# A change to a kernel

A Trainium2 kernel in Tile. Each change is traced through the code before it is run; then its result is given, and at the end why.

## The inputs

From the reference program:

~~~python
D_MODEL = 1024
BATCH = 1
SEQ = 512
DEPTH = 1
D_PLE = 256
HEAD_DIM = 64
ROPE_DIM = HEAD_DIM // 4
ROPE_THETA = 500000.0
N_HEADS_A = 8
N_HEADS_B = 8
WIDTH_A = N_HEADS_A * HEAD_DIM
WIDTH_B = N_HEADS_B * HEAD_DIM
N_IDX_HEADS = 8
IDX_DIM = 64
TOPK_MAX = 256
Q_BLOCK = 128
EPS = 1e-6
NEG = -1e30
SPLITS = (WIDTH_A, HEAD_DIM, HEAD_DIM, WIDTH_A,
          N_IDX_HEADS * IDX_DIM, IDX_DIM, N_IDX_HEADS,
          WIDTH_B, WIDTH_B, WIDTH_B, N_HEADS_B, WIDTH_B)
D_IN = sum(SPLITS)
DEPTH_2 = 2
GRID_W = 64
CTX_LEN = 256
D_MIX = D_MODEL
BRANCH_W = D_MIX // 2
A_HEADS = 8
A_QK = BRANCH_W // (2 * A_HEADS)
A_V = 2 * A_QK
CONV_W = 3
C_HEADS = 8
C_HEAD_DIM = BRANCH_W // C_HEADS
NA_KH = 8
NA_KW = 16
D_GROUPS = 8
D_GROUP_W = BRANCH_W // D_GROUPS
ROPE_BASE = 10000.0
N_EVEN = (DEPTH_2 + 1) // 2
N_ODD = DEPTH_2 // 2
EVEN_IN = 8 * BRANCH_W
ODD_IN = 6 * BRANCH_W
_drawn_inputs = setup_inputs
def setup_inputs(seed=0):
    out = dict(first_inputs(seed))
    for name, value in second_inputs(seed + 1).items():
        if name != "x":
            out[name + "_2"] = value
    return out
def setup_inputs(seed=0):
    import zlib
    import numpy as np
    out = dict(_drawn_inputs(seed))
    spreads = {}
    factors = {'g_post': 13.034,
     'g_ple': 17.108,
     'lam_a_2': 64.0,
     'subln_a_2': 34.301,
     'rpb_c_2': 38.17,
     'b_mod_2': 7.485,
     'norm_pre_2': 2.787,
     'norm_post_2': 3.896}
    for name, (base, spread) in spreads.items():
        noise = np.random.default_rng([zlib.crc32(name.encode()), seed]).standard_normal(out[name].shape)
        drawn = base * np.exp(spread * noise) if base else spread * noise
        out[name] = __import__('jax').numpy.asarray(drawn.astype(out[name].dtype))
    for name, factor in factors.items():
        out[name] = (out[name] * factor).astype(out[name].dtype)
    return out
~~~

## The kernel

This version passes the check below. Parts that the changes do not touch are left out, as marked.

~~~python
import math
from contextlib import ExitStack
import numpy as np
import concourse.bass as bass
import concourse.bacc as bacc
import concourse.tile as tile
from concourse import mybir
from concourse.bass_utils import run_bass_kernel_spmd
F32 = mybir.dt.float32
F32R = mybir.dt.float32r
BF16 = mybir.dt.bfloat16
AF = mybir.ActivationFunctionType
ALU = mybir.AluOpType
AX = mybir.AxisListType
PSUM = bass.MemoryType.PSUM
T = 512
L = 256
# ... lines 18 to 20 left out
FILL = -3.0e38
# ... lines 22 to 79 left out
def host_arrays(I):
# ... lines 81 to 87 left out
    A["ctx"] = f(I["ctx_2"].reshape(L, D))
# ... lines 89 to 107 left out
    A["ident"] = np.eye(128, dtype=np.float32)
    A["cosA"], A["sinA"] = rope_tables()
    return A
class Filler:
    def __init__(self):
        self.q, self.done, self.cost = [], set(), 0
    def add(self, name, gen, cost):
        self.q.append((name, gen, cost))
        self.cost += cost
    def step(self):
        name, gen, cost = self.q[0]
        c = next(gen, None)
        if c is None:
            self.q.pop(0)
            self.done.add(name)
            return 0
        self.cost -= c
        return c
    def pull(self, ns):
        while ns > 0 and self.q:
            ns -= self.step()
    def need(self, name):
        while name not in self.done:
            self.step()
    def drain(self):
        while self.q:
            self.step()
def run(gen):
    for _ in gen:
        pass
class Kernel:
    def __init__(self, tc, nc, A, es):
# ... lines 140 to 143 left out
        P = lambda name, bufs=1, **kw: es.enter_context(tc.tile_pool(name=name, bufs=bufs, **kw))
        self.cst = P("cst")
        self.wpool = P("wpool", 2)
        self.a8 = P("a8", 6)
        self.pacc = P("pacc", 2, space=PSUM)
        self.ptp = P("ptp", 2, space=PSUM)
        self.sm = P("sm", 4)
        nc = self.nc
        self.ident = self.cst.tile([128, 128], F32, name="ident")
        nc.sync.dma_start(self.ident, A["ident"])
# ... lines 154 to 157 left out
    def open_x(self):
        self.xpool_es = ExitStack()
        self.xpool = self.xpool_es.enter_context(
            self.tc.tile_pool(name="xpool", bufs=4, side="right", reuse_waits="tile"))
# ... lines 162 to 164 left out
    def unit(self, pieces, kts, by_k=False):
        nc = self.nc
        n = sum(ap.shape[1] for ap in pieces)
        raw = self.wpool.tile([128, kts, n], F32, tag="raw", name="raw")
        o = 0
        for ap in pieces:
            c = ap.shape[1]
# ... lines 172 to 174 left out
        for i in range(kts * n // 1024 if by_k else n // 128):
            if by_k:
                step = 1024 // n
                src = raw[:, step * i:step * i + step]
            else:
                src = raw[:, :, 128 * i:128 * i + 128]
            hi = self.wpool.tile(list(src.shape), F32R, tag="whi", name="whi", bufs=self.wbufs)
            lo = self.wpool.tile(list(src.shape), F32R, tag="wlo", name="wlo", bufs=self.wbufs)
            nc.scalar.activation(hi, src, AF.Copy)
            self.lo_engine().tensor_tensor(lo, src, hi.bitcast(F32), op=ALU.subtract)
            parts.append((hi, lo))
# ... lines 186 to 190 left out
    def steps_t(self, ps, w, c0, kts, acts, t0, n):
        hi, lo = w[c0 // 128]
        mm = self.nc.tensor.matmul
        for k in range(kts):
# ... lines 195 to 198 left out
            if k % 2:
                yield 6 * n / 2.4
    def steps_n(self, ps, w, c0, n, kts, acts, t0):
        mm = self.nc.tensor.matmul
        per = kts // len(w)
        for k in range(kts):
# ... lines 205 to 210 left out
            if k % 2:
                yield 6 * n / 2.4
    def acc(self, name="acc"):
        return self.pacc.tile([128, 512], F32, tag="acc", name=name)
    def tp(self, name="tp"):
        return self.ptp.tile([128, 512], F32, tag="tp", name=name)
    def small(self, shape, name):
        return self.sm.tile(shape, F32, tag=name, name=name)
    def rstd(self, ss, width, scale=1.0, post=None, name="r"):
        nc = self.nc
        n = ss.shape[1]
        v = self.small([128, n], name + "v")
        nc.gpsimd.tensor_scalar(v, ss, scale / width, EPS, op0=ALU.mult, op1=ALU.add)
        r = self.small([128, n], name + "r")
        nc.gpsimd.tensor_tensor(r, v, self.mhalf[:, 0:n], op=ALU.pow)
        if post is not None:
            r2 = self.small([128, n], name + "p")
            nc.gpsimd.tensor_scalar(r2, r, post, None, op0=ALU.mult)
            r = r2
        return r
    def split_bank(self, hi, lo, src, scale=None):
        nc = self.nc
        if scale is None:
            nc.scalar.activation(hi, src, AF.Copy)
            nc.vector.tensor_tensor(lo, src, hi.bitcast(F32), op=ALU.subtract)
        else:
            nc.scalar.activation(hi, src, AF.Copy, scale=scale)
            nc.vector.scalar_tensor_tensor(lo, src, scale, hi.bitcast(F32), op0=ALU.mult, op1=ALU.subtract)
    def sumsq(self, src, ss, pool, tag):
        junk = pool.tile(list(src.shape), F32, tag=tag, name="junk")
        self.nc.scalar.activation(junk, src, AF.Square, accum_out=ss)
    def norm_cols(self, x, pool):
        nc = self.nc
        ss = self.small([128, 1], "nss")
        xn = pool.tile([128, D], F32, tag="xn", name="xn")
        nc.scalar.activation(xn, x, AF.Square, accum_out=ss)
# ... lines 247 to 249 left out
    def to_T(self, xn, dst, tview, scale=None, bias=None, pool=None):
        nc = self.nc
        for half in range(2):
            ps = self.tp()
            p3 = ps.rearrange("p (k t) -> p k t", k=4)
            for k in range(4):
                kt = 4 * half + k
                nc.tensor.transpose(p3[:, k], xn[:, kt * 128:kt * 128 + 128], self.ident)
# ... lines 258 to 260 left out
            elif bias is None:
                for k in range(4):
                    kt = 4 * half + k
                    hi, lo = tview(dst.hi, half)[:, k], tview(dst.lo, half)[:, k]
                    nc.scalar.activation(hi, p3[:, k], AF.Copy, scale=scale[:, kt:kt + 1])
                    nc.vector.scalar_tensor_tensor(lo, p3[:, k], scale[:, kt:kt + 1], hi.bitcast(F32),
                                                   op0=ALU.mult, op1=ALU.subtract)
            else:
                t = pool.tile([128, 4, 128], F32, tag="modT", name="modT")
                for k in range(4):
                    kt = 4 * half + k
                    nc.scalar.activation(t[:, k], p3[:, k], AF.Identity, bias=bias[:, kt:kt + 1],
                                         scale=scale[:, kt:kt + 1])
                hi, lo = (tview(dst.hi, half), tview(dst.lo, half))
                if len(hi.shape) == 4:
# ... lines 276 to 278 left out
    def new_acts(self, n=4):
        hi = [self.a8.tile([128, 4, 512], F32R, tag="a8", name="ah") for _ in range(n // 2)]
        lo = [self.a8.tile([128, 4, 512], F32R, tag="a8", name="al") for _ in range(n // 2)]
        return Acts(hi, lo, 4)
    def stack_q(self, src, pool, n, name, bufs, scale=None):
# ... lines 284 to 289 left out
    def stack_k(self, srcs, pool, n, name, bufs):
        nc = self.nc
        s = pool.tile([128, 2, 2, n], F32R, tag="kst", name=name, bufs=bufs)
        for src, o in srcs:
            w = src.shape[1]
            for h in range(2):
                own = slice(64 * h, 64 * h + 64)
                hi = s[own, 0, h, o:o + w]
                nc.scalar.activation(hi, src[own], AF.Copy)
# ... lines 299 to 303 left out
    def block1(self):
# ... lines 305 to 312 left out
        nc.gpsimd.affine_select(causal, causal, pattern=[[-1, 128]], compare_op=ALU.is_ge, fill=NEG,
                                base=0, channel_multiplier=1)
        identb = cst.tile([128, 128], BF16, name="identb")
        nc.vector.tensor_copy(identb, self.ident)
# ... lines 317 to 325 left out
        with tc.tile_pool(name="b1in", bufs=2, reuse_waits="tile") as pin:
# ... lines 327 to 337 left out
    def block1_attn(self, hT, ypool, causal, causalb, identb, bf):
# ... lines 339 to 341 left out
        at = es.enter_context(tc.tile_pool(name="at", bufs=2, reuse_waits="tile"))
        ps_s = es.enter_context(tc.tile_pool(name="ps_s", bufs=3, space=PSUM, reuse_waits="tile"))
        ps_pv = es.enter_context(tc.tile_pool(name="ps_pv", bufs=1, space=PSUM, reuse_waits="tile"))
# ... lines 345 to 349 left out
        def rope(ps, scale=1.0):
            t = at.tile([128, T], F32, tag="tt", name="rt", bufs=3)
            nc.scalar.activation(t, ps, AF.Copy, scale=scale)
            sh = at.tile([128, T], F32, tag="tt", name="rsh", bufs=3)
# ... lines 354 to 360 left out
        ps = self.acc()
        self.gemm_t(ps, w, 0, 8, hT, 0, T)
        kk = self.stack_k([(rope(ps), 0)], at, T, "kk", 3)
        ps = self.acc()
        self.gemm_t(ps, w, 128, 8, hT, 0, T)
        misc = at.tile([128, T], F32, tag="tt", name="misc", bufs=3)
        nc.scalar.activation(misc, ps, AF.Copy)
        pt = self.tp()
        for b in range(4):
            nc.tensor.transpose(pt[:, b * 128:b * 128 + 128], misc[:, b * 128:b * 128 + 128], self.ident)
        p3 = pt.rearrange("p (b c) -> p b c", b=4)
# ... lines 372 to 380 left out
        nc.scalar.activation(f2[fr], f2[fr], AF.Exp)
        nc.scalar.activation(f2[fr], f2[fr], AF.Ln, bias=1.0)
# ... lines 383 to 388 left out
        for u in range(2):
            w = self.unit([w_in[:, 1152 + 256 * u:1408 + 256 * u]], 8)
            for c in range(2):
                ps = self.acc()
                self.gemm_t(ps, w, 128 * c, 8, hT, 0, T)
                qi.append(self.stack_q(rope(ps), at, T, "qi", 4))
        masks = {0: causal}
        def score(b):
            n = 128 * (b + 1)
            sc = at.tile([128, n], F32, tag=f"score{b}", name="score", bufs=1)
            for h in range(8):
                ps = ps_s.tile([128, 512], F32, tag="s", name="dots")
# ... lines 401 to 409 left out
                yield
            nc.gpsimd.affine_select(sc[:, n - 128:n], sc[:, n - 128:n], pattern=[[-1, 128]], compare_op=ALU.is_ge,
                                    fill=FILL, base=0, channel_multiplier=1)
            masks[b] = sc
        def topk(b):
            sc = masks[b]
            for _ in range(16):
                m8 = self.small([128, 8], "m8")
                nc.vector.max(m8, sc)
                nc.vector.match_replace(sc, m8, sc, TAKEN)
                yield
            nc.vector.tensor_scalar(sc, sc, 0.5 * (FILL + TAKEN), NEG, op0=ALU.is_gt, op1=ALU.mult)
            yield
        def softmax(ps, bias, n):
            lm = at.tile([128, T], F32, tag="lm", name="lm", bufs=3)
            nm = self.small([128, 1], "nm")
            z = self.small([128, 1], "z")
            rz = self.small([128, 1], "rz")
            nc.vector.tensor_tensor_reduce(lm[:, 0:n], ps[:, 0:n], bias, scale=-1.0, scalar=3e38, op0=ALU.add,
                                           op1=ALU.min, accum_out=nm)
            nc.scalar.activation(lm[:, 0:n], lm[:, 0:n], AF.Exp, bias=nm, scale=-1.0, accum_out=z)
            nc.vector.reciprocal(rz, z)
            nc.vector.tensor_scalar(lm[:, 0:n], lm[:, 0:n], rz, None, op0=ALU.mult)
            return lm
        def attend(b, qf, kf, biasf, vf, pv, diag):
            n = 128 * (b + 1)
            pts = []
            for h in range(2):
                ps = ps_s.tile([128, 512], F32, tag="s", name="s")
                kh, kl = kf(h)
                q = qf(h)[:, b * 128:b * 128 + 128]
                nc.tensor.matmul(ps[:, 0:n], q, kh[:, 0:n], start=True, stop=False)
                if diag:
                    nc.tensor.matmul(ps[:, n - 128:n], identb, causalb, start=False, stop=False)
                nc.tensor.matmul(ps[:, 0:n], q, kl[:, 0:n], start=False, stop=True)
                p = softmax(ps, biasf(h, b, n), n)
                tp = self.tp()
                for k in range(b + 1):
                    nc.tensor.transpose(tp[:, k * 128:k * 128 + 128], p[:, k * 128:k * 128 + 128], self.ident)
                pt = at.tile([128, T], F32, tag="pt", name="pt", bufs=3)
                if h == 0:
                    nc.scalar.activation(pt[:, 0:n], tp[:, 0:n], AF.Copy)
                else:
                    nc.vector.tensor_copy(pt[:, 0:n], tp[:, 0:n])
                pts.append(pt)
            for k in range(b + 1):
                for h in range(2):
                    nc.tensor.matmul(pv[64 * h:64 * h + 64, b * 128:b * 128 + 128], vf(h, k),
                                     pts[h][:, k * 128:k * 128 + 128], start=k == 0, stop=k == b)
        def finish(j, pv, sg, Y):
            y = at.tile([128, T], F32, tag="tt", name="yo", bufs=3)
            nc.vector.tensor_tensor(y, pv, sg, op=ALU.mult)
            self.split_bank(Y.h(j, 0, T), Y.l(j, 0, T), y, scale=0.5)
        vb = self.a8.tile([128, 4, 512], F32, tag="a8", name="vb")
# ... lines 464 to 466 left out
                  [self.a8.tile([128, 4, 512], F32R, tag="a8", name="ybl")], 4)
        fx, qa, sgs = {}, {}, {}
        def vproj(u):
            w = self.unit([w_in[:, 2760 + 256 * u:3016 + 256 * u]], 8, by_k=True)
            for b in range(4):
                ps = self.acc()
                yield from self.steps_n(ps[:, 0:256], w, 0, 256, 8, hT, b * 128)
                nc.scalar.activation(vb[:, b, 256 * u:256 * u + 256], ps[:, 0:256], AF.Copy)
        def fox_proj(j):
# ... lines 476 to 479 left out
            yield from self.steps_t(ps, w, 0, 8, hT, 0, T)
            q = self.stack_q(ps, at, T, "fq", 4, scale=0.125)
            ps = self.acc()
            yield from self.steps_t(ps, w, 128, 8, hT, 0, T)
            k = self.stack_k([(ps, 0)], at, T, "fk", 3)
            fx[j] = (q, k, cb)
        def gates(nm, col, u):
            w = self.unit([w_in[:, col + 256 * u:col + 256 * u + 256]], 8)
            for c in range(2):
                ps = self.acc()
                yield from self.steps_t(ps, w, 128 * c, 8, hT, 0, T)
# ... lines 491 to 493 left out
                sgs[nm, 2 * u + c] = th
        def dsa_proj(u):
            w = self.unit([w_in[:, 256 * u:256 * u + 256]], 8)
            for c in range(2):
                ps = self.acc()
                yield from self.steps_t(ps, w, 128 * c, 8, hT, 0, T)
                qa[2 * u + c] = self.stack_q(rope(ps, 0.125), at, T, "qa", 4)
        F = Filler()
        tile_ns = 24 * T / 2.4
        F.add("f0", fox_proj(0), 2 * tile_ns)
        for u in range(2):
            F.add(f"v{u}", vproj(u), 2 * tile_ns)
        F.add("gb0", gates("b", 3280, 0), 2 * tile_ns)
        F.add("f1", fox_proj(1), 2 * tile_ns)
        F.add("f2", fox_proj(2), 2 * tile_ns)
        F.add("gb1", gates("b", 3280, 1), 2 * tile_ns)
        F.add("f3", fox_proj(3), 2 * tile_ns)
        F.add("q0", dsa_proj(0), 2 * tile_ns)
        F.add("ga0", gates("a", 640, 0), 2 * tile_ns)
        F.add("q1", dsa_proj(1), 2 * tile_ns)
        F.add("ga1", gates("a", 640, 1), 2 * tile_ns)
        for b in range(1, 4):
            for _ in score(b):
                F.pull(2000)
        tk = (s for b in range(1, 4) for s in topk(b))
        def pull(g, n):
            for _ in range(n):
                next(g, None)
        F.need("f0")
        F.need("v1")
        units = 144
        for j in range(4):
            F.need(f"f{j}")
            q, kf, cb = fx[j]
            pv = ps_pv.tile([128, 512], F32, tag="pv", name="pv")
            for b in range(4):
                pull(tk, 3)
                attend(b, lambda h: q[:, h], lambda h: (kf[:, 0, h], kf[:, 1, h]), lambda h, b, n: cb[:, h, 0:n],
                       lambda h, k: vb[:, k, 128 * j + 64 * h:128 * j + 64 * h + 64], pv, True)
                F.pull(F.cost * (b + 3) / units)
                units -= b + 3
                self.mods_step(1)
            F.need(f"gb{j // 2}")
            finish(j, pv, sgs["b", j], yb)
        run(tk)
        for j in range(4):
            F.need(f"q{j // 2}")
            q = qa[j]
            pv = ps_pv.tile([128, 512], F32, tag="pv", name="pv")
            for b in range(4):
                attend(b, lambda h: q[:, h], lambda h: (kk[:, 0, 0], kk[:, 1, 0]), lambda h, b, n: masks[b][:, 0:n],
                       lambda h, k: va[:, k], pv, False)
                F.pull(F.cost * (b + 3) / units)
                units -= b + 3
                self.mods_step(1)
            F.need(f"ga{j // 2}")
            finish(j, pv, sgs["a", j], ya)
        F.drain()
        es.close()
        return ya, yb
    def merge(self, hT, ya, yb):
# ... lines 555 to 558 left out
        mp = mq.enter_context(tc.tile_pool(name="mp", bufs=3, reuse_waits="tile"))
# ... lines 560 to 563 left out
        for u in range(4):
# ... lines 565 to 567 left out
            for i in range(2):
# ... lines 569 to 572 left out
                tas.append(t)
            wb = self.unit([A["w_merge"][:, D + c:D + c + 256]], 8)
            tbs = []
            for i in range(2):
# ... lines 577 to 580 left out
                tbs.append(t)
# ... lines 582 to 608 left out
    def block1_out(self, mT):
# ... lines 610 to 615 left out
        for b in range(4):
            t = op.tile([128, 256], F32, tag="p", name="p", bufs=2)
            nc.sync.dma_start(t, A["p"][b * 128:b * 128 + 128])
            ps = self.tp()
            for k in range(2):
                nc.tensor.transpose(ps[:, 128 * k:128 * k + 128], t[:, 128 * k:128 * k + 128], self.ident)
# ... lines 622 to 636 left out
        def evac(b, u, ps):
            nc.vector.tensor_copy(os_[b][:, 256 * u:256 * u + 256], ps)
            self.sumsq(ps, sss[b][:, u:u + 1], op, "junk")
            if u == 3:
                s = self.small([128, 1], "sss")
                nc.vector.tensor_reduce(s, sss[b], op=ALU.add, axis=AX.X)
# ... lines 643 to 647 left out
        def evac2(b, u, ps):
# ... lines 649 to 653 left out
            if u == 3:
                s = self.small([128, 1], "sss")
                nc.vector.tensor_reduce(s, sss[b], op=ALU.add, axis=AX.X)
                r = self.rstd(s, D, scale=0.25, post=0.5, name="e")
# ... lines 658 to 678 left out
    def mods_step(self, n):
        for _ in range(n):
            next(self.mods_iter, None)
    def modulation(self):
        nc, A, cst = self.nc, self.A, self.cst
        for l in range(2):
            W = A[f"w_mod{l}"]
            vec = {}
            for nm in ("b_mod", "norm_pre", "norm_post"):
                vec[nm] = cst.tile([128, 24 if nm == "b_mod" else 8], F32, name=f"{nm}{l}")
                nc.scalar.dma_start(vec[nm], A[f"{nm}{l}"].rearrange("(k p) -> p k", p=128))
            for r in range(2):
                self.mods[l, r] = cst.tile([128, 24], F32, name=f"mod{l}_{r}")
            for j in range(24):
# ... lines 693 to 700 left out
                nc.scalar.activation(prt, ps[:, 0:128], AF.Copy)
                yield
                cols = self.tp("modc")
# ... lines 704 to 716 left out
    def col_to_row(self, col, pool, name):
        nc = self.nc
        row = pool.tile([128, D], F32, name=name, bufs=1)
        for half in range(2):
            dg = pool.tile([128, 4, 128], F32, tag="dg", name="dg", bufs=1)
            for k in range(4):
                nc.gpsimd.tensor_scalar(dg[:, k], self.ident, col[:, 4 * half + k:4 * half + k + 1], None, op0=ALU.mult)
# ... lines 724 to 726 left out
            nc.scalar.activation(row[:, 512 * half:512 * half + 512], ps, AF.Copy)
        return row
    def new_ctx_acts(self):
        return Acts([self.a8.tile([128, 8, L], F32R, tag="a8", name="ch")],
                    [self.a8.tile([128, 8, L], F32R, tag="a8", name="cl")], 8)
    def ctx_to_T(self, tiles, mod, pool, dst):
        for b in range(2):
            xn = self.norm_cols(tiles[b], pool)
            self.to_T(xn, dst, lambda t, half: t[0][:, 4 * half:4 * half + 4, b * 128:b * 128 + 128],
                      scale=mod[:, 8:16], bias=mod[:, 0:8], pool=pool)
    def lam_setup(self):
        nc, A, cst = self.nc, self.A, self.cst
        la = cst.tile([128, 4, 32], F32, name="la")
        nc.scalar.dma_start(la, A["lam_a"].partition_broadcast(128))
        pr = cst.tile([128, 2, 32], F32, name="lpr")
        nc.vector.tensor_tensor(pr, la[:, 0::2], la[:, 1::2], op=ALU.mult)
        s = cst.tile([128, 2], F32, name="lsum")
        nc.vector.tensor_reduce(s, pr, op=ALU.add, axis=AX.X)
        nc.scalar.activation(s, s, AF.Exp)
        self.neglam = cst.tile([128, 1], F32, name="neglam")
        nc.vector.tensor_tensor(self.neglam, s[:, 1:2], s[:, 0:1], op=ALU.subtract)
        nc.vector.tensor_scalar(self.neglam, self.neglam, 0.8 - 0.6 * math.exp(0.0), None, op0=ALU.subtract)
        self.subln = cst.tile([128, 1], F32, name="subln")
        nc.scalar.dma_start(self.subln, A["subln"].rearrange("(p o) -> p o", o=1))
        nc.vector.tensor_scalar(self.subln, self.subln, 0.5 * (1.0 - (0.8 - 0.6 * math.exp(0.0))), None, op0=ALU.mult)
        self.convw = cst.tile([128, 4, 3], F32, name="convw")
        for w in range(3):
            nc.scalar.dma_start(self.convw[:, :, w], A["conv"][w].rearrange("(j p) -> p j", p=128))
        nc.vector.tensor_scalar(self.convw, self.convw, 0.5, None, op0=ALU.mult)
    def even(self, hx, hc):
        nc, tc, A = self.nc, self.tc, self.A
        W = A["w_even"]
        N = T + L
        es = ExitStack()
        mp = es.enter_context(tc.tile_pool(name="e_mx", bufs=1, reuse_waits="tile"))
        mx = mp.tile([128, 8, N], F32, name="mx")
        es2 = ExitStack()
        at = es2.enter_context(tc.tile_pool(name="e_at", bufs=2, reuse_waits="tile"))
        ps_s = es2.enter_context(tc.tile_pool(name="e_s", bufs=2, space=PSUM, reuse_waits="tile"))
        cosL = at.tile([128, T], F32, name="cosL", bufs=1)
        sinL = at.tile([128, T], F32, name="sinL", bufs=1)
        nc.scalar.dma_start(cosL, A["cosL"])
        nc.scalar.dma_start(sinL, A["sinL"])
        v = at.tile([128, 6, 512], F32, name="v", bufs=1)
        def proj(w, c0, fx, fc):
            ps = self.acc()
            yield from self.steps_t(ps, w, c0, 8, hx, 0, T)
            fx(ps)
            ps = self.acc()
            yield from self.steps_t(ps[:, 0:L], w, c0, 8, hc, 0, L)
            fc(ps[:, 0:L])
        def rope_proj(w, c0, scale, name):
            t = at.tile([128, N], F32, tag="tt", name=name, bufs=3)
            def fx(ps):
                nc.scalar.activation(t[:, 0:T], ps, AF.Copy, scale=scale)
                sh = at.tile([128, T], F32, tag="sh", name="sh", bufs=1)
                nc.vector.stream_shuffle(sh, t[:, 0:T], XOR8)
                nc.gpsimd.tensor_tensor(t[:, 0:T], t[:, 0:T], cosL, op=ALU.mult)
                nc.vector.tensor_tensor(sh, sh, sinL, op=ALU.mult)
                nc.vector.tensor_tensor(t[:, 0:T], t[:, 0:T], sh, op=ALU.add)
            yield from proj(w, c0, fx, lambda ps: nc.scalar.activation(t[:, T:N], ps, AF.Copy, scale=scale))
            return t
        def stack(t, h, tag, dup, lo_at):
            s = at.tile([96, 2, N], F32R, tag=tag, name=tag, bufs=2)
            for m in range(2):
                src = t[64 * h + 32 * m:64 * h + 32 * m + 32]
# ... lines 793 to 842 stand in the diff
                nc.tensor.transpose(tp[:, 128 * k:128 * k + 128], oT[:, 128 * k:128 * k + 128], self.ident)
            o = tp[:, 0:384].rearrange("p (q d) -> p q d", d=64)
            sq = at.tile([128, 6, 64], F32, tag="y", name="sq", bufs=1)
            nc.scalar.activation(sq, o, AF.Square)
            ss = self.small([128, 6], "ss6")
            nc.vector.tensor_reduce(ss, sq, op=ALU.add, axis=AX.X)
            rz = self.small([128, 6], "rz6")
            nc.vector.reciprocal(rz, zs)
            nc.gpsimd.tensor_tensor(ss, ss, rz, op=ALU.mult)
            nc.gpsimd.tensor_tensor(ss, ss, rz, op=ALU.mult)
            r = self.rstd(ss, 64, name="h")
            nc.gpsimd.tensor_tensor(r, r, rz, op=ALU.mult)
            c = 64 * (h % 2)
            nc.vector.tensor_tensor(yN[:, :, c:c + 64], o, r.unsqueeze(2).broadcast_to((128, 6, 64)), op=ALU.mult)
        def post(j, yN, sg):
            for g in range(2):
                tp = self.tp()
                for k in range(3):
                    nc.tensor.transpose(tp[:, 128 * k:128 * k + 128], yN[:, 3 * g + k], self.ident)
                nc.vector.scalar_tensor_tensor(mx[:, j, 384 * g:384 * g + 384], tp[:, 0:384], self.subln,
                                               sg[:, 384 * g:384 * g + 384], op0=ALU.mult, op1=ALU.mult)
        def gate_into(dst):
            def f(lo, hi):
                def g(ps):
                    nc.scalar.activation(dst[:, lo:hi], ps, AF.Tanh, scale=0.5)
                    nc.vector.scalar_tensor_tensor(dst[:, lo:hi], dst[:, lo:hi], 1.0, ps, op0=ALU.add, op1=ALU.mult)
                return g
            return f(0, T), f(T, N)
        def conv(j):
            w = self.unit([W[:, 2560 + 128 * j:2688 + 128 * j], W[:, 3072 + 128 * j:3200 + 128 * j]], 8)
            z = at.tile([128, N], F32, tag="cv", name="z", bufs=2)
            yield from proj(w, 0, lambda ps: nc.scalar.activation(z[:, 0:T], ps, AF.Copy),
                            lambda ps: nc.scalar.activation(z[:, T:N], ps, AF.Copy))
            yield from proj(w, 128, lambda ps: nc.vector.tensor_tensor(z[:, 0:T], z[:, 0:T], ps, op=ALU.mult),
                            lambda ps: nc.vector.tensor_tensor(z[:, T:N], z[:, T:N], ps, op=ALU.mult))
            y = mx[:, 4 + j]
            cw = self.convw[:, j]
            nc.vector.tensor_scalar(y, z, cw[:, 1:2], None, op0=ALU.mult)
            for s0, s1 in ((0, T), (T, N)):
                nc.vector.scalar_tensor_tensor(y[:, s0 + 1:s1], z[:, s0:s1 - 1], cw[:, 0:1], y[:, s0 + 1:s1],
                                               op0=ALU.mult, op1=ALU.add)
                nc.vector.scalar_tensor_tensor(y[:, s0:s1 - 1], z[:, s0 + 1:s1], cw[:, 2:3], y[:, s0:s1 - 1],
                                               op0=ALU.mult, op1=ALU.add)
            w = self.unit([W[:, 2048 + 128 * j:2176 + 128 * j], W[:, 3584 + 128 * j:3712 + 128 * j]], 8)
            yield from proj(w, 0, lambda ps: nc.vector.tensor_tensor(y[:, 0:T], y[:, 0:T], ps, op=ALU.mult),
                            lambda ps: nc.vector.tensor_tensor(y[:, T:N], y[:, T:N], ps, op=ALU.mult))
            th = at.tile([128, N], F32, tag="cv", name="gth", bufs=2)
            yield from proj(w, 128, *gate_into(th))
            nc.gpsimd.tensor_tensor(y, y, th, op=ALU.mult)
        def vproj(u):
            w = self.unit([W[:, 1024 + 256 * u:1280 + 256 * u]], 8, by_k=True)
            for b in range(6):
                ps = self.acc()
                a, t0 = (hx, 128 * b) if b < 4 else (hc, 128 * (b - 4))
                yield from self.steps_n(ps[:, 0:256], w, 0, 256, 8, a, t0)
                nc.scalar.activation(v[:, b, 256 * u:256 * u + 256], ps[:, 0:256], AF.Copy)
        qk, sgs = {}, {}
        def qk_proj(j):
            w = self.unit([W[:, 128 * j:128 * j + 128], W[:, 512 + 128 * j:640 + 128 * j]], 8)
            q = yield from rope_proj(w, 0, 32 ** -0.5, "qt")
            k = yield from rope_proj(w, 128, 1.0, "kt")
            qk[j] = q, k
        def gate(j):
            w = self.unit([W[:, 1536 + 128 * j:1664 + 128 * j]], 8)
            sg = at.tile([128, N], F32, tag="sg", name="sg", bufs=1)
            yield from proj(w, 0, *gate_into(sg))
            sgs[j] = sg
        def stacks(h):
            q, k = qk[h // 2]
            return stack(q, h % 2, "qs", 64, 32), stack(k, h % 2, "ks", 32, 64)
        tile_ns = 24 * N / 2.4
        F = Filler()
        F.add("qk0", qk_proj(0), 2 * tile_ns)
        for u in range(2):
            F.add(f"v{u}", vproj(u), 2 * tile_ns)
        for j in range(4):
            if j < 3:
                F.add(f"qk{j + 1}", qk_proj(j + 1), 2 * tile_ns)
# ... lines 921 to 953 stand in the diff
        mcT = self.new_ctx_acts()
        for k in (4, 5, 6, 7, 0, 1, 2, 3):
            self.split_bank(mxT.h(k, 0, T), mxT.l(k, 0, T), mx[:, k, 0:T])
        for g in (1, 0):
            k = slice(4 * g, 4 * g + 4)
            self.split_bank(mcT.hi[0][:, k], mcT.lo[0][:, k], mx[:, k, T:N])
        es.close()
        return mxT, mcT
    def residual(self, l, mod, W, jobs, pool, done):
        nc = self.nc
        rows = [self.col_to_row(mod[r][:, 16:24], pool, f"grow{r}") for r in range(2 if l == 0 else 1)]
        os_ = [pool.tile([128, D], F32, name=f"ro{i}") for i in range(len(jobs))]
        sss = [pool.tile([128, 4], F32, name=f"rs{i}") for i in range(len(jobs))]
        for u in range(4):
            w = self.unit([W[:, 256 * u:256 * u + 256]], 8, by_k=True)
            for i, (acts, b, res, r) in enumerate(jobs):
                ps = self.acc()[:, 0:256]
                self.gemm_n(ps, w, 0, 256, 8, acts, 128 * b)
                nc.vector.tensor_copy(os_[i][:, 256 * u:256 * u + 256], ps)
                self.sumsq(ps, sss[i][:, u:u + 1], pool, "junk")
                if u == 3:
                    s = self.small([128, 1], "sss")
                    nc.vector.tensor_reduce(s, sss[i], op=ALU.add, axis=AX.X)
                    rs = self.rstd(s, D, name="o")
                    nc.vector.scalar_tensor_tensor(os_[i], os_[i], rs, rows[r], op0=ALU.mult, op1=ALU.mult)
                    nc.vector.tensor_tensor(res, res, os_[i], op=ALU.add)
                    done(i, res)
    def odd(self, hx, hc):
        nc, tc, A = self.nc, self.tc, self.A
        W = A["w_odd"]
        N = T + L
        es = ExitStack()
        mp = es.enter_context(tc.tile_pool(name="o_mx", bufs=1, reuse_waits="tile"))
        mx = mp.tile([128, 8, T], F32, name="mx1")
        es2 = ExitStack()
        at = es2.enter_context(tc.tile_pool(name="o_at", bufs=2, reuse_waits="tile"))
        ps_s = es2.enter_context(tc.tile_pool(name="o_s", bufs=4, space=PSUM, reuse_waits="tile"))
        v = at.tile([128, 6, 512], F32, name="v", bufs=1)
        vs = at.tile([128, 3, 512], F32, name="vs", bufs=1)
        nab = [at.tile([128, 512], F32, name=f"nab{i}", bufs=1) for i in range(4)]
        for t in nab:
            nc.gpsimd.memset(t[:, 256:512], 0.0)
        unperm = lambda m: m.rearrange("p (r c) -> p c r", r=8)
        perm3 = lambda s: s.rearrange("p (c r) -> p c r", r=8)
        def attend(j, b, q, kf, pv):
            pts = []
            for h in range(2):
                nc.sync.dma_start(nab[2 * (b % 2) + h][:, 0:256], A["nab"][2 * j + h, :, b])
                ps = ps_s.tile([128, 512], F32, tag="s", name="s")
                qq = q[:, h, b * 128:b * 128 + 128]
                w0 = WIN[b]
                nc.tensor.matmul(ps[:, 0:256], qq, kf[:, 0, h, w0:w0 + 256], start=True, stop=False)
                nc.tensor.matmul(ps[:, 0:256], qq, kf[:, 1, h, w0:w0 + 256], start=False, stop=True)
                nc.tensor.matmul(ps[:, 256:512], qq, kf[:, 0, h, T:N], start=True, stop=False)
                nc.tensor.matmul(ps[:, 256:512], qq, kf[:, 1, h, T:N], start=False, stop=True)
                nm = self.small([128, 1], "nm")
                z = self.small([128, 1], "z")
                rz = self.small([128, 1], "rz")
                p = at.tile([128, 512], F32, tag="p", name="p", bufs=2)
                nc.vector.tensor_tensor_reduce(p, ps, nab[2 * (b % 2) + h], scale=-1.0, scalar=3e38, op0=ALU.add,
                                               op1=ALU.min, accum_out=nm)
                nc.scalar.activation(p, p, AF.Exp, bias=nm, scale=-1.0, accum_out=z)
                nc.vector.reciprocal(rz, z)
                nc.vector.tensor_scalar(p, p, rz, None, op0=ALU.mult)
                tp = self.tp()
                for k in range(4):
                    nc.tensor.transpose(tp[:, 128 * k:128 * k + 128], p[:, 128 * k:128 * k + 128], self.ident)
                pt = at.tile([128, 512], F32, tag="pt", name="pt", bufs=2)
                if h == 0:
                    nc.scalar.activation(pt, tp, AF.Copy)
                else:
                    nc.vector.tensor_copy(pt, tp)
                pts.append(pt)
            vk = {0: (v[:, 0], v[:, 1]), 1: (vs[:, 0], vs[:, 1]), 2: (vs[:, 1], vs[:, 2]), 3: (v[:, 2], v[:, 3])}[b]
            vk = vk + (v[:, 4], v[:, 5])
            for k in range(4):
                for h in range(2):
                    c = 128 * j + 64 * h
                    nc.tensor.matmul(pv[64 * h:64 * h + 64, 128 * b:128 * b + 128], vk[k][:, c:c + 64],
                                     pts[h][:, 128 * k:128 * k + 128], start=k == 0, stop=k == 3)
# ... lines 1034 to 1040 left out
        def head():
            for u in range(2):
                w = self.unit([W[:, 1024 + 256 * u:1280 + 256 * u]], 8, by_k=True)
                for b in range(6):
# ... lines 1045 to 1047 left out
                    nc.scalar.activation(v[:, b, 256 * u:256 * u + 256], ps[:, 0:256], AF.Copy)
                yield
# ... lines 1050 to 1052 left out
            for i in range(2):
                w = self.unit([W[:, 512 + 256 * i:768 + 256 * i]], 8)
                for c in range(2):
                    t = at.tile([128, N], F32, tag="kt", name="kt", bufs=4)
                    ps = self.acc()
                    self.gemm_t(ps, w, 128 * c, 8, hx, 0, T)
                    nc.scalar.activation(t[:, 0:T], ps, AF.Copy)
                    ps = self.acc()
                    self.gemm_t(ps[:, 0:L], w, 128 * c, 8, hc, 0, L)
                    nc.vector.tensor_copy(t[:, T:N], ps[:, 0:L])
                    kts.append(t)
                yield
            for j in range(4):
# ... lines 1066 to 1069 left out
                yield
                kf = self.stack_k([(kts[j], 0)], at, N, "nk", 2)
                sg = gate(w, 128)
                yield
                pv = self.acc("pv")
                for b in range(4):
                    attend(j, b, q, kf, pv)
                    yield
                nc.vector.scalar_tensor_tensor(unperm(mx[:, j]), perm3(pv), 0.5, perm3(sg), op0=ALU.mult, op1=ALU.mult)
                yield
        def fourier():
# ... lines 1081 to 1089 left out
            dhl = self.a8.tile([128, 8, 258], F32R, tag="a8", name="dhl")
# ... lines 1091 to 1094 left out
            for j in range(4):
# ... lines 1096 to 1099 left out
                nc.scalar.activation(unperm(t), perm3(ps), AF.Copy)
# ... lines 1101 to 1105 left out
                yield
                gd = gate(w, 128)
                yield
                ev4 = self.a8.tile([128, 4, 512], F32R, tag="a8", name="ev4")
# ... lines 1110 to 1120 left out
                v256 = self.small([128, 1], "v256")
                nc.vector.tensor_copy(v256, ps[:, 0:1])
                yield
# ... lines 1124 to 1138 left out
                yield
        f = fourier()
        for i, _ in enumerate(head()):
            if i >= 4:
                next(f, None)
        for _ in f:
# ... lines 1145 to 1151 left out
    def load_ctx(self, pool):
        out = []
        for b in range(2):
            t = pool.tile([128, D], F32, name=f"ctx{b}")
            self.nc.sync.dma_start(t, self.A["ctx"][b * 128:b * 128 + 128])
            out.append(t)
        return out
    def block2(self, x2, out):
# ... lines 1160 to 1162 left out
        with tc.tile_pool(name="m_p", bufs=2, reuse_waits="tile") as mp:
# ... lines 1164 to 1169 left out
            for b in range(4):
                nc.sync.dma_start(xd[b * 128:b * 128 + 128], x2[b])
                xn = self.norm_cols(x2[b], mp)
                self.to_T(xn, hx, lambda t, half: t[half][:, :, b * 128:b * 128 + 128], scale=m[:, 8:16],
                          bias=m[:, 0:8], pool=mp)
        self.m_es.close()
        yield
# ... lines 1177 to 1180 left out
        with tc.tile_pool(name="r_p", bufs=1, reuse_waits="tile") as rp:
            jobs = []
            for b in range(4):
                t = rp.tile([128, D], F32, name=f"rx{b}")
                nc.sync.dma_start(t, xd[b * 128:b * 128 + 128])
                jobs.append((mxT, b, t, 0))
            for b, t in enumerate(self.load_ctx(rp)):
                jobs.append((mcT, b, t, 1))
            hx, hc = self.new_acts(), self.new_ctx_acts()
            def done(i, t):
                xn = self.norm_cols(t, rp)
                if i < 4:
                    nc.sync.dma_start(x3d[i * 128:i * 128 + 128], t)
                    self.to_T(xn, hx, lambda d, half: d[half].rearrange("p k (c r) -> p k r c", r=8)
                              [:, :, 2 * i:2 * i + 2, :], scale=mods[1][0][:, 8:16], bias=mods[1][0][:, 0:8], pool=rp)
                else:
                    b = i - 4
                    self.to_T(xn, hc, lambda d, half: d[0][:, 4 * half:4 * half + 4, b * 128:b * 128 + 128],
                              scale=mods[1][1][:, 8:16], bias=mods[1][1][:, 0:8], pool=rp)
# ... lines 1200 to 1203 left out
        with tc.tile_pool(name="f_p", bufs=1, reuse_waits="tile") as rp:
            jobs = []
            for b in range(4):
                t = rp.tile([128, D], F32, name=f"fx{b}")
                nc.sync.dma_start(t, x3d[b * 128:b * 128 + 128])
                jobs.append((mxT, b, t, 0))
# ... lines 1210 to 1212 left out
def build(tc, nc, A, out):
    with ExitStack() as es:
# ... lines 1215 to 1219 left out
        for _ in g:
            pass
def kernel(**inputs):
    nc = bacc.Bacc("TRN2", target_bir_lowering=False, num_devices=1)
    arrays, A = {}, {}
    for name, a in host_arrays({k: np.asarray(v) for k, v in inputs.items()}).items():
        arrays[f"in_{name}_dram"] = a
        A[name] = nc.dram_tensor(f"in_{name}_dram", a.shape, mybir.dt.from_np(a.dtype), kind="ExternalInput").ap()
# ... lines 1228 to 1232 left out
~~~

## The check

Each version is built for the chip and then run in the instruction-level simulator with its race detector on. The run must end, and the outputs must be finite and agree with the reference within bounds. A version can fail by a data race, a semaphore race, a deadlock, NaN or inf, wrong values, a read of memory that it has not written, or a refusal by the build. The simulator fills memory that was never written with NaN and refuses most reads of bytes that still belong to an earlier tile. Tile gives a tile its slot at its first write; tiles of one tag take their slots in the order in which the code first writes them, while other ready work may be reordered; a deadlock over slots is found when the kernel is built. The race detector takes semaphore waits and drains, with what follows from them, as order. Queue order serves between TensorE's matmuls and transposes, except in the row-tile case below; on another engine it does not order a compute instruction's write after an earlier compute instruction's read, whatever the distance. It also counts as data races, when nothing orders them, two engines on one PSUM bank and 32-partition quadrant, reads included; two matmuls from different row tiles of one tiling mode into one bank and quadrant; and two Pool instructions in which different Q7 cores both read or both write the same 16 partitions, the cores being counted from each operand's start partition. A wait on an engine's compute instruction covers its earlier compute instructions. Most reads of SBUF or PSUM bytes last written under another tensor's name are refused, padding included.

## Change 1, to the kernel above

~~~diff
--- before.py
+++ after.py
@@ -793,50 +793,47 @@
                 self.split_bank(s[0:32, m], s[lo_at:lo_at + 32, m], src)
             nc.gpsimd.dma_start(s[dup:dup + 32], s[0:32])
             return s
-        def attend(h, qs, ks, g, oT, zs):
-            k0, n = (0, N) if g < 2 else (T, L)
-            nk = n // 128
-            pts = []
-            for i in range(2):
-                qb = 2 * g + i
-                z1 = self.small([128, 1], "z1")
-                z = (zs[:, qb:qb + 1], z1)
-                P = []
-                for m in range(2):
-                    ps = ps_s.tile([128, 1024], F32, tag="s", name="s")
-                    q = qs[:, m, qb * 128:qb * 128 + 128]
-                    if n == N:
-                        nc.tensor.matmul(ps[:, 0:T], q, ks[:, m, 0:T], start=True, stop=True)
-                        nc.tensor.matmul(ps[:, T:N], q, ks[:, m, T:N], start=True, stop=True)
-                    else:
-                        nc.tensor.matmul(ps[:, 0:L], q, ks[:, m, T:N], start=True, stop=True)
-                    nm = self.small([128, 1], "nm")
-                    nc.vector.tensor_reduce(nm, ps[:, 0:n], op=ALU.max, axis=AX.X, negate=True)
-                    p = at.tile([128, N], F32, tag="p", name="p", bufs=4)
-                    nc.scalar.activation(p[:, 0:n], ps[:, 0:n], AF.Exp, bias=nm, accum_out=z[m])
-                    P.append(p[:, 0:n])
-                r1 = self.small([128, 1], "r1")
-                nc.vector.reciprocal(r1, z1)
-                nc.vector.tensor_scalar(r1, r1, z[0], self.neglam, op0=ALU.mult, op1=ALU.mult)
-                nc.vector.scalar_tensor_tensor(P[0], P[1], r1, P[0], op0=ALU.mult, op1=ALU.add)
-                yield
-                pt = at.tile([128, N], F32, tag="pt", name="pt", bufs=2)
-                step = 3 if nk == 6 else 2
-                for c in range(0, nk, step):
-                    tp = self.tp()
-                    for k in range(step):
-                        nc.tensor.transpose(tp[:, 128 * k:128 * k + 128], P[0][:, 128 * (c + k):128 * (c + k) + 128],
-                                            self.ident)
-                    nc.scalar.activation(pt[:, 128 * c:128 * (c + step)], tp[:, 0:128 * step], AF.Copy)
-                pts.append(pt)
-                yield
+        def scores(qs, ks, qb, zs):
+            n = N if qb < 4 else L
+            z1 = self.small([128, 1], "z1")
+            z = (zs[:, qb:qb + 1], z1)
+            P = []
+            for m in range(2):
+                ps = ps_s.tile([128, 1024], F32, tag="s", name="s")
+                q = qs[:, m, qb * 128:qb * 128 + 128]
+                if n == N:
+                    nc.tensor.matmul(ps[:, 0:T], q, ks[:, m, 0:T], start=True, stop=True)
+                    nc.tensor.matmul(ps[:, T:N], q, ks[:, m, T:N], start=True, stop=True)
+                else:
+                    nc.tensor.matmul(ps[:, 0:L], q, ks[:, m, T:N], start=True, stop=True)
+                nm = self.small([128, 1], "nm")
+                nc.vector.tensor_reduce(nm, ps[:, 0:n], op=ALU.max, axis=AX.X, negate=True)
+                p = at.tile([128, N], F32, tag="p", name="p", bufs=4)
+                nc.scalar.activation(p[:, 0:n], ps[:, 0:n], AF.Exp, bias=nm, accum_out=z[m])
+                P.append(p[:, 0:n])
+            r1 = self.small([128, 1], "r1")
+            nc.vector.reciprocal(r1, z1)
+            nc.vector.tensor_scalar(r1, r1, z[0], self.neglam, op0=ALU.mult, op1=ALU.mult)
+            nc.vector.scalar_tensor_tensor(P[0], P[1], r1, P[0], op0=ALU.mult, op1=ALU.add)
+            return P[0]
+        def weights_T(P):
+            n = P.shape[1]
+            pt = at.tile([128, N], F32, tag="pt", name="pt", bufs=2)
+            step = 3 if n == N else 2
+            for c in range(0, n // 128, step):
+                tp = self.tp()
+                for k in range(step):
+                    nc.tensor.transpose(tp[:, 128 * k:128 * k + 128], P[:, 128 * (c + k):128 * (c + k) + 128], self.ident)
+                nc.scalar.activation(pt[:, 128 * c:128 * (c + step)], tp[:, 0:128 * step], AF.Copy)
+            return pt
+        def values(h, g, pts, oT):
+            k0, nk = (0, 6) if g < 2 else (4, 2)
             pv = self.tp("pv")
             for k in range(nk):
                 for i in range(2):
-                    nc.tensor.matmul(pv[64 * i:64 * i + 64, 0:128], v[:, k0 // 128 + k, 64 * h:64 * h + 64],
+                    nc.tensor.matmul(pv[64 * i:64 * i + 64, 0:128], v[:, k0 + k, 64 * h:64 * h + 64],
                                      pts[i][:, 128 * k:128 * k + 128], start=k == 0, stop=k == nk - 1)
             nc.vector.tensor_copy(oT[:, g * 128:g * 128 + 128], pv[:, 0:128])
-            yield
         def normed(h, oT, yN, zs):
             tp = self.tp()
             for k in range(3):
@@ -921,33 +918,55 @@
             F.add(f"g{j}", gate(j), tile_ns)
             F.add(f"c{j}", conv(j), 4 * tile_ns)
         F.need("qk0")
-        st = stacks(0)
         F.need("v0")
-        units = 8 * 14
-        for h in range(8):
-            j = h // 2
-            if h == 4:
+        left = 8 * 17.0
+        def fill(w):
+            nonlocal left
+            F.pull(F.cost * w / max(left, w))
+            left -= w
+        heads = {}
+        def begin(h):
+            F.need(f"qk{h // 2}")
+            oT = at.tile([128, 384], F32, tag="oT", name="oT", bufs=2)
+            heads[h] = stacks(h) + (self.small([128, 6], "zs"), oT)
+        def ahead(i):
+            if i >= len(order):
+                return None
+            h, qb = order[i]
+            if h not in heads:
+                begin(h)
+            qs, ks, zs, _ = heads[h]
+            P = scores(qs, ks, qb, zs)
+            if qb == 3 and h < 7:
+                begin(h + 1)
+            return P
+        order = [(h, qb) for h in range(8) for qb in range(6)]
+        late, rest = [], []
+        nxt = ahead(0)
+        for i, (h, qb) in enumerate(order):
+            P, nxt = nxt, ahead(i + 1)
+            j, w = h // 2, 1 if qb < 4 else 0.5
+            fill(w)
+            q = (rest, late)[qb % 2 == 0]
+            if q:
+                q.pop(0)()
+            if qb == 1 and h == 4:
                 F.need("v1")
-            if h % 2 == 0:
-                yN = at.tile([128, 6, 128], F32, tag="yN", name="yN", bufs=1)
-            oT = at.tile([128, 384], F32, tag="oT", name="oT", bufs=2)
-            zs = self.small([128, 6], "zs")
-            for g in range(3):
-                for _ in attend(h, st[0], st[1], g, oT, zs):
-                    F.pull(F.cost / max(units, 1) * (1 if g < 2 else 0.5))
-                    units -= 1 if g < 2 else 0.5
-                if g == 1 and h < 7:
-                    F.need(f"qk{(h + 1) // 2}")
-                    nst = stacks(h + 1)
-            st = nst
-            normed(h, oT, yN, zs)
-            F.pull(F.cost / max(units, 1))
-            units -= 1
-            if h % 2 == 1:
-                F.need(f"g{j}")
-                post(j, yN, sgs[j])
-                F.pull(F.cost / max(units, 1))
-                units -= 1
+            if qb % 2 == 0:
+                pts = []
+            pts.append(weights_T(P))
+            fill(w)
+            if qb % 2:
+                late.append(lambda a=(h, qb // 2, pts, heads[h][3]): values(*a))
+            if qb == 5:
+                if h % 2 == 0:
+                    yN = at.tile([128, 6, 128], F32, tag="yN", name="yN", bufs=1)
+                rest.append(lambda a=(h, heads[h][3], yN, heads[h][2]): normed(*a))
+                if h % 2:
+                    F.need(f"g{j}")
+                    rest.append(lambda a=(j, yN, sgs[j]): post(*a))
+        for f in late + rest:
+            f()
         F.drain()
         es2.close()
         mxT = self.new_acts()
~~~

### Trace

1. Hunk by hunk.
- First hunk: `attend` is split into `scores` (PSUM tag "s", SBUF tag "p", smalls z1, nm, r1), `weights_T` (tags "tp", "pt") and `values` (tag "tp" as pv, writes oT). `k0` becomes a block index.
- Second hunk: the loop over h and g becomes 48 (h, qb) pairs. `scores` runs one pair ahead through `ahead`. `begin` makes stacks, zs and oT per head. `values` waits in `late`; `normed` and `post` wait in `rest`. The filler gets a budget `left = 8 * 17.0`. No new tag and no changed bufs is printed.

2. Indices. `k0, nk = (0, 6) if g < 2 else (4, 2)`: the old form gave 0 or T//128 = 4, with nk 6 or 2. The same v blocks are read. For qb 4 and 5, `n` is L, so `P[0]` is 256 wide. `weights_T` then takes step 2 and one trip, writing pt[:, 0:256], and `values` reads only k = 0, 1. For 768, step 3 gives c = 0, 3 and covers all columns. No unwritten column of pt is read.

3. Do deferred closures run in dependency order? `q = (rest, late)[qb % 2 == 0]` picks late on even qb and rest on odd.
- values(0,0) is appended at (0,1) and popped at (0,2).
- values(0,1) is appended at (0,3) and popped at (0,4).
- values(0,2) is appended at (0,5) and popped at (1,0).
- normed(0) is appended at (0,5) and popped at (1,1), after all three values.
- normed(1) and post(0) are appended at (1,5) and popped at (2,1) and (2,3).
- normed(2) is appended at (2,5), with rest empty before it.
- At (7,5) late holds values(7,2) and rest holds normed(7), post(3); `late + rest` runs them in that order.

Nothing is dropped and each reader follows its writers.

4. Are the captured objects right? Defaults `a=(h, qb // 2, pts, heads[h][3])` bind at append time. `pts = []` makes a fresh list at even qb, and both entries are appended before the closure at odd qb. yN is created at even h, qb 5, and the same object serves h and h + 1. `sgs[j]` is bound after `F.need(f"g{j}")`, so the key exists.

5. Slots of "p", bufs 4. Pair 0 takes two slots, pair 1 two more, both before `weights_T` of pair 0. Pair 2 is scored inside trip 1, reusing pair 0's slots. `P[0]` is last read by the transposes of trip 0 and `P[1]` by the `scalar_tensor_tensor` in `scores`, both emitted earlier. The last trip calls `ahead(48)`, which returns None. No first write waits on a reader that stands later in the code.

6. Slots of "pt", bufs 2. At (0,2) the pop of values(0,0) stands before `pts.append(weights_T(P))`, so the reader precedes the slot's next first write. At (1,0), values(0,2) is also popped before the transposes. Closed by the position of `q.pop(0)()`.

7. oT (2), zs (4), yN (1). oT takes its slot at the first `values` copy, not in `begin`. values(1,0) is emitted at (1,2), after normed(0) at (1,1), so two slots suffice. zs of h + 1 is first written in the scores emitted during (h,5); two live of four. Its six columns are written by six score calls before normed reads them. yN for h = 2 is first written at (3,1), while post(0), the last reader of the earlier yN, is at (2,3).

8. "qs"/"ks", bufs 2. stacks(h + 1) is emitted inside `ahead` just after scores(h,3), that is in trip (h,2). It takes the slot of stacks(h − 1), whose last reader is scores(h − 1, 5), emitted in trip (h − 1, 4). Closed.

9. Could the filler run ahead of the "tt" tiles, bufs 3, or "sg", bufs 1? This is the place where a new budget can build a cycle. One tile_ns is 24·768/2.4 = 7680 ns. After qk0 and v0 the queue, ending in tiles, is: v1 2, qk1 4, g0 5, c0 9, qk2 11, g1 12, c1 16, qk3 18, g2 19, c2 23, g3 24, c3 28. Each head's fill weight is 4·2 + 2·1 = 10, against left = 136.
- "tt": qk1's k needs the slot of q0, whose last reader is stacks(1), emitted in trip (0,2) after fills of 4, about 0.8 tile. qk1's k begins past tile 3. Closed.
- qk2's k needs q1 released by stacks(3) in trip (2,2). g0 is done before the need for it at (1,5), with the queue already near 6 tiles, and fills add about 23·5/116, near 1, so the place is about 7; qk2 starts at 9. Closed.
- qk3 starts at 16 and its k needs stacks(5) in trip (4,2). The queue there stands at 12 plus about 0.8. Closed.
- "sg": g1 starts at 11, and post(0) is emitted in (2,3) with the queue near 8. g2 starts at 18; post(1) is emitted in (4,3), near 13. g3 starts at 23; post(2) is emitted in (6,3), near 20. Each sg is read in code before the next is written.

10. The budget itself: total weight is 80 of 136, so fills never exhaust `left`, and `max(left, w)` stays left. The residue is emitted by the needs and by `F.drain()`, which precedes `es2.close()` and the `split_bank` reads of mx. All conv rows are therefore written before being read.

11. v availability: values(4,0) is the first to use columns 256 and up, and is popped at (4,2). `F.need("v1")` is at (4,1), and v1 already precedes qk1 in the queue. values(0,0) follows `F.need("v0")`.

12. PSUM. Tag "s" has two tiles of two banks, tp 2 and acc 2, eight banks as before. The pv accumulations in `values` use output partitions 64·i, distinct quadrants, with K = 128 and each quadrant's own start, so neither start clears the other's bits; the Trainium skill's PSUM page gives the zero region as bank × quadrants written. pv and transposes are separate tiles. `ahead` places score matmuls ahead of the transposes, but scores need only stacks and a "s" slot, freed by that slot's reduce and Exp, which depend on nothing later.

13. Names and operands. `nonlocal left` finds a local of `even`. `order` is assigned before `ahead(0)` is called. In `ahead`, `h` and `qb` are its own locals. Every instruction keeps its old engine and operand kinds, and r1, z and neglam are used as before. The semaphores come from Tile's tracking of the same accesses; the change sets none by hand.

14. Weighing: the closures preserve dataflow, and every ring of slots has its readers before the reuse. The riskiest access is the next sg or "tt" write issued by the filler; the queue count of step 9 closes it, since `left = 8 * 17.0` keeps the filler slow. Next is pt, closed by `q.pop(0)()` standing before `weights_T`. The change does not alter the body of `stack`. The version is expected to pass.

Verdict before the run: it passes the check (chance of passing: 88 in 100).

### Result

The version passed the check.

## Why change 1 passed

A near version deadlocked:

~~~text
DeadlockException: Deadlock detected!
Tile pt_7735 (needed by I-7740, InstActivation from kernel.py::827) is waiting for a slot of tag 'pt' (without tag= or offset=, a tile's tag is its name) of pool 'e_at' (bufs=2); all of that tag's slots are held by pt_7559, pt_7633.
Tile pv_7795 (needed by I-7796, InstMatmult from kernel.py::834) is waiting for a slot of tag 'tp' of pool 'ptp' (bufs=2); all of that tag's slots are held by tp_7736, tp_7741.
Tile p_7896 (needed by I-7897, InstActivation from kernel.py::812) is waiting for a slot of tag 'p' (without tag= or offset=, a tile's tag is its name) of pool 'e_at' (bufs=4); all of that tag's slots are held by p_7668, p_7763, p_7840, p_7889.
[cut]
~~~

From that version to this one:

~~~diff
--- before.py
+++ after.py
@@ -942,5 +942,5 @@
             return P
         order = [(h, qb) for h in range(8) for qb in range(6)]
-        late = []
+        late, rest = [], []
         nxt = ahead(0)
         for i, (h, qb) in enumerate(order):
@@ -948,6 +948,7 @@
             j, w = h // 2, 1 if qb < 4 else 0.5
             fill(w)
-            if late:
-                late.pop(0)()
+            q = (rest, late)[qb % 2 == 0]
+            if q:
+                q.pop(0)()
             if qb == 1 and h == 4:
                 F.need("v1")
@@ -961,9 +962,9 @@
                 if h % 2 == 0:
                     yN = at.tile([128, 6, 128], F32, tag="yN", name="yN", bufs=1)
-                late.append(lambda a=(h, heads[h][3], yN, heads[h][2]): normed(*a))
+                rest.append(lambda a=(h, heads[h][3], yN, heads[h][2]): normed(*a))
                 if h % 2:
                     F.need(f"g{j}")
-                    late.append(lambda a=(j, yN, sgs[j]): post(*a))
-        for f in late:
+                    rest.append(lambda a=(j, yN, sgs[j]): post(*a))
+        for f in late + rest:
             f()
         F.drain()
~~~

The tightest place is tag "pt", `bufs=2`. A pair's two tiles are released by its `values`, which itself needs a "tp" slot for pv; where the next pair's first `weights_T` takes both "tp" slots, as at 768 columns, that call must stand before it. `q = (rest, late)[qb % 2 == 0]` ensures this: `late` receives one entry per odd qb and gives it up on the next even trip, ahead of `pts.append(weights_T(P))`.

The near version has one list and also pops before `weights_T`. By hand trace, (1,5) appends values(1,2), normed(1) and post(0). They leave at (2,0), (2,1) and (2,2), so values(2,0), appended at (2,1), leaves only at (2,3). Yet `weights_T` of (2,2) already needs a third "pt".

The message shows that cycle: pt_7735 waits for two held "pt" slots. pv_7795 waits for "tp", held by tp_7736 and tp_7741, likely that `weights_T`'s transposes, whose copies must write pt_7735. The held "pt" tiles likely await the matmuls into pv_7795. The p_7896 wait likely follows from the stalled transposes. Head 2 comes from the code; the message names no head.

The rule is the stated check's: slots go at first write, in code order within a tag. The build found the cycle, so nothing reached a chip.

The trace in hindsight. Step 6, with step 3's pop list, decided it, but closed too loosely: "Closed by the position of `q.pop(0)()`" is false as the guard, since the near version pops at the same position and deadlocks. The parity choice of list is what holds, and step 6 tried no trip of head 2.

Step 9: "23·5/116" should be 23·4/116, about 0.8, because both fills of (1,5) precede `F.need(f"g{j}")`. "12 plus about 0.8" should be 16·4/96, about 0.7. Its conclusions stand.

Step 12: "scores need only stacks and a "s" slot" is false; "p" and small slots are needed too.

Step 14 ranked the filler's writes riskiest; the near run points at "pt". The pass settles the slot doubts of steps 5 to 9 for the build.

To carry over. When a change defers the readers of a double-buffered tile into a queue popped once per trip, run the queue through the trip with the most entries waiting, and check that each reader is still emitted before the first write that needs its slot.
